# A change to a kernel

A Trainium2 kernel in raw Bass. Each change is traced through the code before it is run; then its result is given, and at the end why.

## The inputs

From the reference program:

~~~python
D_MODEL = 1024
BATCH = 1
SEQ = 256
DEPTH = 4
CHUNK = 64
Q_BLOCK = 128
HEAD_DIM = 64
FOX_HEADS = D_MODEL // HEAD_DIM
DIFF_HEADS = D_MODEL // (2 * HEAD_DIM)
ROT_DIM = HEAD_DIM // 4
ROPE_THETA = 500000.0
CONV_WIDTH = 31
D_FF = ((8 * D_MODEL // 3 + 127) // 128) * 128
N_MIXERS = 3
N_FOX = (DEPTH + 2) // 3
N_CONV = (DEPTH + 1) // 3
N_DIFF = DEPTH // 3
EPS = 1e-6
kernel_name = 'hybrid_fox_conformer_diffattn_trunk'
~~~

The reference program's inputs, by name, type and shape:

~~~text
x: float32 [1, 256, 1024]
positions: int32 [1, 256]
norm_ffn1: float32 [4, 1024]
norm_mix: float32 [4, 1024]
norm_ffn2: float32 [4, 1024]
ffn1_w_gate: float32 [4, 1024, 2816]
ffn1_w_up: float32 [4, 1024, 2816]
ffn1_w_down: float32 [4, 2816, 1024]
ffn2_w_gate: float32 [4, 1024, 2816]
ffn2_w_up: float32 [4, 1024, 2816]
ffn2_w_down: float32 [4, 2816, 1024]
fox_w_in: float32 [2, 1024, 3088]
fox_b_f: float32 [2, 16]
fox_q_gain: float32 [2, 64]
fox_k_gain: float32 [2, 64]
fox_w_out: float32 [2, 1024, 1024]
conv_w_pw1: float32 [1, 1024, 2048]
conv_b_pw1: float32 [1, 2048]
conv_w_dw: float32 [1, 31, 1024]
conv_b_dw: float32 [1, 1024]
conv_ln_g: float32 [1, 1024]
conv_ln_b: float32 [1, 1024]
conv_w_pw2: float32 [1, 1024, 1024]
conv_b_pw2: float32 [1, 1024]
diff_w_in: float32 [1, 1024, 3072]
diff_q_gain: float32 [1, 64]
diff_k_gain: float32 [1, 64]
diff_lambda_q1: float32 [1, 64]
diff_lambda_k1: float32 [1, 64]
diff_lambda_q2: float32 [1, 64]
diff_lambda_k2: float32 [1, 64]
diff_sub_gain: float32 [1, 128]
diff_w_out: float32 [1, 1024, 1024]
~~~

## The kernel

This version passes the check below. Parts that the changes do not touch are left out, as marked.

~~~python
import math
from contextlib import ExitStack
import concourse.bass as bass
from concourse import mybir
F32 = mybir.dt.float32
F32R = mybir.dt.float32r
I32 = mybir.dt.int32
BF16 = mybir.dt.bfloat16
ALU = mybir.AluOpType
ACT = mybir.ActivationFunctionType
AX = mybir.AxisListType
P = 128
DEPTH = 4
SEQ = 256
D = 1024
KT = D // P
D_FF = ((8 * D // 3 + 127) // 128) * 128
PAIRS = D_FF // 256
HEAD = 64
FOX_HEADS = D // HEAD
GROUPS = D // 256
TAPS = 31
# ... lines 23 to 32 stand in the diff
MASKED = -1e30
ROUND = 1.5 * 2.0 ** 23
TWO_PI_1, TWO_PI_2 = 6.28125, 1.9350051879882812e-3
TWO_PI_3 = 2.0 * math.pi - TWO_PI_1 - TWO_PI_2
MIXERS = ["fox", "conv", "diff"]
PHASES = [k for i in range(DEPTH) for k in ("ffn", MIXERS[i % 3], "ffn")]
BLOCKS = {"ffn": 2 * PAIRS + 4 * len(DOWN), "fox": 4 * GROUPS, "conv": 3 * GROUPS, "diff": 4 * GROUPS}
NORM_COL = 0
PW1_COL = NORM_COL + 3 * DEPTH * KT
DW_B_COL = PW1_COL + 16
LN_G_COL = DW_B_COL + KT
LN_B_COL = LN_G_COL + KT
# ... lines 45 to 51 stand in the diff
    n_blocks = starts[-1]
    def number(i):
        family = {"ffn": ("ffn",), "fox": ("fox", "diff"), "diff": ("fox", "diff"), "conv": ("conv",)}[phases[i]]
        return sum(k in family for k in phases[:i])
    def layer_of(i):
        return i // 3
    with ExitStack() as ctx:
        def sb(name, shape, dt=F32):
            return ctx.enter_context(nc.sbuf_tensor("sb_" + name, shape, dt))
        def sem(name):
            return ctx.enter_context(nc.semaphore(name))
        with ExitStack() as landing:
            raw = landing.enter_context(nc.sbuf_tensor("sb_raw", [P, RING, 2048], F32))
# ... lines 65 to 67 left out
        x_square = sb("x_square", [P, KT, SEQ])
# ... lines 69 to 72 left out
        root = sb("root", [P, SEQ + 2])
        inv_rms = sb("inv_rms", [P, SEQ + 2])
        gate_in = sb("gate_in", [P, 512])
        gate_silu = sb("gate_silu", [P, 512])
        gate_scaled = sb("gate_scaled", [P, 512])
        hidden = sb("hidden", [P, 512])
# ... lines 79 to 88 left out
        ones_bf = sb("ones_bf", [P, P], BF16)
        wide = sb("wide", [P, 4096])
        neg_cum_wide = wide[:, 0:FOX_HEADS * SEQ // 2].bitcast(BF16)
# ... lines 92 to 99 stand in the diff
        chunked = sb("chunked", [P, 384])
        swap = sb("swap", [P, P])
        vec = sb("vec", [P, VEC_COLS])
        vec_rows = wide[:, 2048:2560].rearrange("p (a n) -> p a n", a=4)
        head_rows = wide[0:7, 2560:2560 + P]
        eps = sb("eps", [P, 1])
# ... lines 106 to 109 left out
        pos_int = wide[:, 2688:2944].bitcast(I32)
        pos = wide[:, 2944:3200]
        angle, turns = wide[:, 3200:3456], wide[:, 3456:3712]
# ... lines 113 to 115 left out
        lam_rows = wide[:, 3712:3968].rearrange("p (a n) -> p a n", a=4)
        lam_products = wide[:, 3968:4096].rearrange("p (a n) -> p a n", a=2)
        lam_sums = sb("lam_sums", [P, 2])
        lam_exps = sb("lam_exps", [P, 2])
        lam_gap = sb("lam_gap", [P, 1])
        neg_lam = sb("neg_lam", [P, 1])
        with ExitStack() as during_ffn:
# ... lines 123 to 128 stand in the diff
        qT, kT = sb("qT", [P, 512]), sb("kT", [P, 512])
        v_nat = sb("v_nat", [P, 2, 256])
        scores = [sb(f"scores{i}", [P, 384]) for i in range(2)]
        probsT = [sb(f"probsT{i}", [P, 384]) for i in range(2)]
        neg_max = [sb(f"neg_max{i}", [P, 2]) for i in range(2)]
        inv_sum = [sb(f"inv_sum{i}", [P, 2]) for i in range(2)]
        o_copy, o_square, o_normal = hidden, gate_in, gate_silu
        o_inv = sb("o_inv", [P, 512])
# ... lines 137 to 144 stand in the diff
        names = (
            "x_loaded norm_loaded vec_loaded const_loaded pool_consts dve_consts out_stored "
            "block_done out_bank_done sumsq_done high_ready low_ready "
# ... lines 148 to 151 left out
            "q_sum_done k_sum_done q_normed k_normed q_swapped k_swapped q_cos q_sin k_cos k_sin "
            "q_ready k_ready v_ready v_half_ready scores_done score_added masked exp_ready exp_half "
            "inv_sum_ready probs_ready probs_half probs_turned probsT_ready pv_done o_high_ready o_bank_free "
# ... lines 155 to 166 stand in the diff
        def slot(t, b):
            return t[:, b % RING, :]
        def width(b):
# ... lines 170 to 175 left out
        def out_banks(T):
            return slice(2 * (T % 2), 2 * (T % 2) + 2)
# ... lines 178 to 181 left out
        def over_tokens(row, n=2):
            return row.unsqueeze(1).broadcast_to([P, n, SEQ])
        fox_scale = HEAD ** -0.5
# ... lines 185 to 194 stand in the diff
        block = ctx.enter_context(nc.Block())
        @block.sync
        def _(sp):
            def load(b, src):
                if b >= RING:
                    sp.wait_ge(S["block_done"], b - RING + 1)
                dst = slot(raw, b)[:, 0:width(b)].rearrange("p (k n) -> p k n", k=src.shape[1])
                sp.dma_start(dst, src).then_inc(raw_landed[b % RING], 16)
            def columns(w, at):
                return w[:, bass.ds(at, 256)].rearrange("(k p) n -> p k n", p=P)
            def rows(w, at):
                return w[bass.ds(at, 256), :].rearrange("(f p) n -> p f n", p=P)
            def small_loads():
                at = 0
                for name in ("conv_b_pw1", "conv_b_dw", "conv_ln_g", "conv_ln_b", "conv_b_pw2"):
# ... lines 210 to 219 stand in the diff
                        sp.dma_start(head_rows[r:r + n, HEAD * half:HEAD * half + HEAD], A[name]
                                      ).then_inc(S["vec_loaded"], 16)
                    r += n
                sp.dma_start(head_rows[6:7, :], A["diff_sub_gain"]).then_inc(S["vec_loaded"], 16)
                sp.dma_start(pos_int, A["positions"].broadcast_to([P, SEQ])).then_inc(S["const_loaded"], 16)
                sp.dma_start(fox_bias_rows[:, :], A["fox_b_f"]).then_inc(S["const_loaded"], 16)
# ... lines 226 to 231 stand in the diff
                b, n, layer = starts[i], number(i), layer_of(i)
                if kind == "ffn":
                    which = "ffn1" if i % 3 == 0 else "ffn2"
                    wg, wu, wd = (A[f"{which}_w_{m}"][layer] for m in ("gate", "up", "down"))
                    for p in range(PAIRS):
                        load(b + 2 * p, columns(wg, 256 * p))
                        load(b + 2 * p + 1, columns(wu, 256 * p))
                        if i == 0 and p == 0:
                            small_loads()
                    for T in range(4):
                        for c, (first, last) in enumerate(DOWN):
# ... lines 243 to 253 stand in the diff
                    if kind == "fox":
                        if n:
                            sp.wait_ge(S["gate_w_ready"], which)
                        sp.dma_start(gate_w[:, :, :],
                                     w_in[:, 3 * D:3 * D + FOX_HEADS].rearrange("(k p) n -> p k n", p=P)
                                     ).then_inc(S["gate_w_loaded"], 16)
                    for j in range(GROUPS):
                        for part in range(3):
                            load(b + 3 * j + part, columns(w_in, part * D + 256 * j))
                    for j in range(GROUPS):
                        load(b + 3 * GROUPS + j, rows(w_out, 256 * j))
            for T in range(4):
                for tt in range(2):
                    sp.wait_ge(S["token_tile_1_copied" if tt else "token_tile_0_copied"], T + 1)
                    cols = slice(T * 256, (T + 1) * 256)
                    sp.dma_start(out[0, tt * P:(tt + 1) * P, cols], by_token[tt][:, cols]
                                 ).then_inc(S["out_stored"], 16)
            sp.wait_ge(S["out_stored"], 128)
        @block.gpsimd
        def _(pool):
            zero = [ident, ones_heads, swap, causal, chunked]
            for t in zero:
# ... lines 276 to 284 stand in the diff
                                   channel_multiplier=1).then_inc(S["pool_consts"], 1)
                pool.wait_ge(S["pool_consts"], done + 1)
                pool.memset(chunked[0:HEAD, at + HEAD:at + P], MASKED).then_inc(S["pool_consts"], 1)
                pool.wait_ge(S["pool_consts"], done + 2)
                done += 2
            for m in range(2):
                r = slice(HEAD * m, HEAD * m + HEAD)
                pool.memset(ones_heads[r, r], 1.0).then_inc(S["pool_consts"], 1)
                pool.wait_ge(S["pool_consts"], done + 1 + m)
            def fold_squares(i):
                c, total, two = 7 * i, square_sum[:, :], square_pair[:, :]
                def add(dst, a, b):
                    pool.tensor_tensor(dst, a, b, ALU.add).then_inc(S["square_folded"], 1)
# ... lines 298 to 301 left out
                for T in (1, 2, 3):
                    pool.wait_ge(S["xsq_ready"], 4 * i + T + 1)
                    add(two, x_square[:, 2 * T, :], x_square[:, 2 * T + 1, :])
                    pool.wait_ge(S["square_folded"], c + 2 * T)
                    add(total, total, two)
                    if T < 3:
                        pool.wait_ge(S["square_folded"], c + 2 * T + 1)
            def spread_cums(w):
                pool.wait_ge(S["cum_parts_ready"], w + 1)
                shape = [P, 4, SEQ]
                for g in range(GROUPS):
                    heads = slice(4 * g, 4 * g + 4)
# ... lines 314 to 329 stand in the diff
                    spread_cums(i // 9)
# ... lines 331 to 341 stand in the diff
            for kind, name in enumerate(("norm_ffn1", "norm_mix", "norm_ffn2")):
                act.dma_start(vec_rows[32 * kind:32 * kind + 32, 0, :], rows_of(A[name])).then_inc(S["norm_loaded"], 16)
            def split_high(b):
                if b >= n_blocks:
                    return
                act.wait_ge(raw_landed[b % RING], 16 * (b // RING + 1))
                act.activation(slot(w_high, b)[:, 0:width(b)], slot(raw, b)[:, 0:width(b)], ACT.Copy
                               ).then_inc(S["high_ready"], 1)
            def high_and_square(i, T):
                col = NORM_COL + (i % 3) * DEPTH * KT + layer_of(i) * KT
# ... lines 352 to 357 left out
            def boundary(i):
# ... lines 359 to 367 left out
                width = SEQ + 2 if phases[i] in ("fox", "diff") else SEQ
# ... lines 369 to 371 left out
                act.activation(root[:, 0:width], bank[3 if phases[i] == "ffn" else 7][:, 0:width], ACT.Sqrt,
                               scale=1.0 / D, bias=eps[:, :]).then_inc(S["root_ready"], 1)
# ... lines 374 to 382 left out
            def ffn(i):
# ... lines 384 to 389 left out
                def silu(p):
                    act.wait_ge(S["gate_in_ready"], PAIRS * f + p + 1)
                    act.activation(gate_silu[:, :], gate_in[:, :], ACT.Silu).then_inc(S["silu_ready"], 1)
# ... lines 393 to 413 left out
            def attention(i):
                a, b, fox = number(i), starts[i], phases[i] == "fox"
                w = i // 9
                def inverse(x, g, u):
# ... lines 418 to 424 left out
                    act.activation(buf[:, :], buf[:, :], ACT.Exp, scale=-0.5).then_inc(S[x + "_inv_ready"], 1)
                def square(x, g, u):
                    src, dst = {"q": (q_raw, q_square), "k": (k_raw, k_square)}[x]
                    act.wait_ge(S[x + "_raw_ready"], 4 * a + g + u + 1)
                    act.activation(dst[:, :], src[:, :], ACT.Square).then_inc(S[x + "_sq_ready"], 1)
# ... lines 430 to 536 left out
                else:
# ... lines 538 to 554 left out
                    split_high(e + 5)
            def conv(i):
                b = starts[i]
                for j in range(GROUPS):
                    split_high(b + 2 * j + 2)
                    split_high(b + 2 * j + 3)
                    act.wait_ge(S["conv_g_ready"], j + 1)
                    for m in range(2):
# ... lines 563 to 579 stand in the diff
                    act.wait_ge(S["ln_scaled"], T + 1)
                    for t in (2 * T, 2 * T + 1):
                        act.activation(ln_work[:, t, :], y_conv[:, t, :], ACT.Silu,
                                       scale=vec[:, LN_G_COL + t:LN_G_COL + t + 1],
                                       bias=vec[:, LN_B_COL + t:LN_B_COL + t + 1]).then_inc(S["ln_silu"], 1)
# ... lines 585 to 592 stand in the diff
                boundary(i)
                {"ffn": ffn, "fox": attention, "diff": attention, "conv": conv}[kind](i)
            for T in range(4):
                act.wait_ge(S["final_turned"], 2 * T + 2)
# ... lines 597 to 599 left out
        def _(dve):
            def split_low(b):
                if b >= n_blocks:
                    return
                dve.wait_ge(S["high_ready"], b + 1)
                dve.tensor_tensor(slot(w_low, b)[:, 0:width(b)], slot(raw, b)[:, 0:width(b)],
                                  slot(w_high, b)[:, 0:width(b)].bitcast(F32), ALU.subtract
                                  ).then_inc(S["low_ready"], 1)
# ... lines 608 to 614 left out
            def update_x(i, T):
# ... lines 616 to 627 left out
                elif phases[i - 1] == "ffn":
                    sums = banks[:, out_banks(T), :]
                    dve.scalar_tensor_tensor(xT[:, 2 * T:2 * T + 2, :], sums[:, :, SEQ:], 0.5,
                                             xT[:, 2 * T:2 * T + 2, :], ALU.mult, ALU.add).then_inc(S["x_half"], 1)
                    dve.wait_ge(S["x_half"], 4 * sum(k == "ffn" for k in phases[:i - 1]) + T + 1)
                    dve.scalar_tensor_tensor(xT[:, 2 * T:2 * T + 2, :], sums[:, :, 0:SEQ], 0.5,
                                             xT[:, 2 * T:2 * T + 2, :], ALU.mult, ALU.add).then_inc(S["x_ready"], 1)
                else:
                    dve.tensor_tensor(xT[:, 2 * T:2 * T + 2, :], pair(bank[T][:, :]), xT[:, 2 * T:2 * T + 2, :],
                                      ALU.add).then_inc(S["x_ready"], 1)
            def x_lows(i, T):
                col = NORM_COL + (i % 3) * DEPTH * KT + layer_of(i) * KT
# ... lines 640 to 644 left out
            def boundary(i):
                col = NORM_COL + (i % 3) * DEPTH * KT + layer_of(i) * KT
# ... lines 647 to 666 left out
                width = SEQ + 2 if phases[i] in ("fox", "diff") else SEQ
                dve.wait_ge(S["root_ready"], i + 1)
                dve.reciprocal(inv_rms[:, 0:width], root[:, 0:width]).then_inc(S["inv_rms_ready"], 1)
                dve.wait_ge(S["inv_rms_ready"], i + 1)
            def before_tables():
# ... lines 672 to 675 left out
                dve.tensor_reduce(lam_sums[:, :], lam_products, AX.X, ALU.add).then_inc(S["lam_step"], 1)
                dve.wait_ge(S["vec_turned"], 1)
                dve.tensor_copy(rope_cols[:, :], bank[6][:, ROPE_AT:ROPE_AT + 3]).then_inc(S["rope_step"], 1)
                dve.tensor_copy(pos, pos_int).then_inc(S["rope_step"], 1)
                dve.wait_ge(S["rope_step"], 2)
                dve.tensor_scalar(angle[:, :], pos, rope_cols[:, 0:1], None, ALU.mult).then_inc(S["rope_step"], 1)
                dve.wait_ge(S["rope_step"], 3)
                dve.tensor_scalar(turns[:, :], angle[:, :], 1.0 / (2.0 * math.pi), ROUND, ALU.mult, ALU.add
# ... lines 684 to 686 left out
                for n, part in enumerate((TWO_PI_1, TWO_PI_2, TWO_PI_3)):
                    dve.wait_ge(S["rope_step"], 5 + n)
                    dve.scalar_tensor_tensor(angle[:, :], turns[:, :], -part, angle[:, :], ALU.mult, ALU.add
                                             ).then_inc(S["rope_step"], 1)
                dve.wait_ge(S["rope_step"], 8)
# ... lines 692 to 698 stand in the diff
                for col, n, scale in ((HEAD_COL, 2, fox_scale), (HEAD_COL + 4, 1, fox_scale),
                                      (HEAD_COL + 6, 1, 1.0 - lambda_init)):
                    dve.tensor_scalar(vec[:, col:col + n], vec[:, col:col + n], scale, None, ALU.mult
                                      ).then_inc(S["vec_copied"], 1)
                dve.tensor_copy(fox_bias[:, :], bank[6][0:FOX_HEADS, BIAS_AT:BIAS_AT + 2]).then_inc(S["rope_step"], 1)
            def after_tables():
# ... lines 705 to 708 left out
                dve.tensor_scalar(neg_lam[:, :], lam_gap[:, :], -lambda_init, None, ALU.add).then_inc(S["lam_step"], 1)
# ... lines 710 to 712 left out
                dve.tensor_scalar(sinT[:, :], sinT[:, :], rope_cols[:, 1:2], None, ALU.mult).then_inc(S["rope_step"], 1)
# ... lines 714 to 719 left out
            def ffn(i):
                b, f = starts[i], number(i)
                def gate(p):
# ... lines 723 to 725 left out
                    dve.tensor_tensor(gate_part[:, :, :], banks[:, at:at + 2, 0:SEQ], gate_part[:, :, :],
                                      ALU.add).then_inc(S["gate_sum_ready"], 1)
                    dve.wait_ge(S["gate_sum_ready"], c)
                    dve.tensor_tensor(pair(gate_in[:, :]), gate_part[:, :, :], over_tokens(inv_rms[:, 0:SEQ]),
                                      ALU.mult).then_inc(S["gate_in_ready"], 1)
                def scaled(p):
                    dve.wait_ge(S["silu_ready"], PAIRS * f + p + 1)
                    dve.tensor_tensor(pair(gate_scaled[:, :]), pair(gate_silu[:, :]), over_tokens(inv_rms[:, 0:SEQ]),
                                      ALU.mult).then_inc(S["gate_scaled_ready"], 1)
                def up(p):
# ... lines 736 to 738 left out
                    dve.tensor_tensor(up_part[:, :, :], banks[:, at:at + 2, 0:SEQ], up_part[:, :, :],
                                      ALU.add).then_inc(S["up_sum_ready"], 1)
# ... lines 741 to 775 left out
            def attention(i):
# ... lines 777 to 779 left out
                def raw_part(x, j, u):
                    src, dst = {"q": (bank[0], q_raw), "k": (bank[1], k_raw)}[x]
# ... lines 782 to 787 left out
                def normed(x, j, u):
# ... lines 789 to 791 left out
                    dst, ready = (fin, "_ready") if fox else (raw_, "_normed")
                    dve.scalar_tensor_tensor(dst[:, :], raw_[:, :], vec[:, gain[x]:gain[x] + 1], inv[:, :],
                                             ALU.mult, ALU.mult).then_inc(S[x + ready], 1)
# ... lines 795 to 805 left out
                def rotary_sum(x, j, u):
# ... lines 807 to 809 left out
                    dve.tensor_tensor(fin[:, :], x_cos[:, :], x_sin[:, :], ALU.add).then_inc(S[x + "_ready"], 1)
                def mask_and_max(m, g, u):
# ... lines 812 to 815 left out
                    for qb, cols in parts:
                        if fox:
                            cq = neg_cum_q[:, bass.ds(u * 4 + (FOX_HEADS * qb + 4 * g + m), 1)]
                            dve.scalar_tensor_tensor(s[:, cols], src[:, cols], cq, causal[:, cols],
                                                     ALU.subtract, ALU.add).then_inc(S["score_added"], 1)
# ... lines 821 to 837 left out
                def combine(h, g, u):
# ... lines 839 to 843 left out
                    for qb, cols in enumerate((slice(0, P), slice(P, 384))):
                        dve.tensor_scalar(scores[0][:, cols], scores[0][:, cols], inv_sum[0][:, qb:qb + 1], None,
                                          ALU.mult).then_inc(S["probs_half"], 1)
# ... lines 847 to 862 left out
                def o_normalised(g, u):
                    dve.wait_ge(S["o_inv_ready"], g + u + 1)
                    dve.scalar_tensor_tensor(o_normal[:, :], o_copy[:, :], vec[:, HEAD_COL + 6:HEAD_COL + 7],
                                             o_inv[:, :], ALU.mult, ALU.mult).then_inc(S["o_normed"], 1)
# ... lines 867 to 884 left out
                def split_cum():
# ... lines 886 to 888 left out
                    if w:
                        dve.wait_ge(S["neg_cum_ready"], GROUPS * w)
                    for c in range(3):
                        rows = slice(32 * c, 32 * c + FOX_HEADS)
                        dve.tensor_copy(cum_part[:, :], neg_cumT[:, :]).then_inc(S["cum_split_step"], 1)
                        dve.wait_ge(S["cum_split_step"], 7 * w + 3 * c + 1)
                        ins = dve.tensor_copy(cum_parts[rows, :], cum_part[:, :])
                        if c < 2:
                            ins.then_inc(S["cum_split_step"], 1)
                            dve.tensor_tensor(neg_cumT[:, :], neg_cumT[:, :], cum_part[:, :], ALU.subtract
                                              ).then_inc(S["cum_split_step"], 1)
                            dve.wait_ge(S["cum_split_step"], 7 * w + 3 * c + 3)
                        else:
                            ins.then_inc(S["cum_parts_ready"], 1)
# ... lines 903 to 987 left out
                else:
# ... lines 989 to 995 left out
                    split_low(e + 2)
# ... lines 997 to 999 left out
                    split_low(e + 3)
                    split_low(e + 4)
                    o_normalised(g, 0)
                    o_part(g, 0)
# ... lines 1004 to 1034 stand in the diff
                                      over_tokens(inv_rms[:, 0:SEQ]), ALU.mult).then_inc(S["conv_g_ready"], 1)
                    dve.wait_ge(S["conv_a_ready"], j + 1)
# ... lines 1037 to 1064 stand in the diff
                dve.reciprocal(ln_inv[:, :], root[:, 0:SEQ]).then_inc(S["ln_inv_ready"], 1)
                dve.wait_ge(S["ln_inv_ready"], 1)
                for T in range(4):
                    dve.tensor_tensor(y_conv[:, 2 * T:2 * T + 2, :], y_conv[:, 2 * T:2 * T + 2, :],
                                      over_tokens(ln_inv[:, :]), ALU.mult).then_inc(S["ln_scaled"], 1)
                for T in range(4):
                    dve.wait_ge(S["o_high_ready"], o_before[i] + T + 1)
# ... lines 1072 to 1079 stand in the diff
            dve.wait_ge(S["dve_consts"], 3)
            half = ROT // 2
            per_head = rope_rows[:, :, :].rearrange("o r (h a c) -> o r h a c", h=2, c=half)
            for c in range(half):
                dve.memset(per_head[:, 0, :, 0:2, c], ROPE_THETA ** (-2.0 * c / ROT)).then_inc(S["dve_consts"], 1)
            dve.memset(per_head[:, 1, :, 0, :], -1.0).then_inc(S["dve_consts"], 1)
            dve.memset(per_head[:, 1, :, 1, :], 1.0).then_inc(S["dve_consts"], 1)
            dve.memset(per_head[:, 2, :, 0:2, :], 1.0).then_inc(S["dve_consts"], 1)
            dve.memset(row_sum[0][:, :], 1.0).then_inc(S["o_bank_free"], 1)
            dve.memset(cum_parts[:, :], 0.0).then_inc(S["dve_consts"], 1)
            dve.memset(ones_bf[:, :], 1.0).then_inc(S["dve_consts"], 1)
            dve.memset(head_of_row[:, :], 0.0).then_inc(S["dve_consts"], 1)
            dve.wait_ge(S["pool_consts"], N_POOL_CONSTS)
            for h in range(2):
                for c in range(2):
                    dve.tensor_copy(swap[:, HEAD * h + half * c:HEAD * h + half * (c + 1)],
                                    ident[:, HEAD * h + half * (1 - c):HEAD * h + half * (2 - c)]
                                    ).then_inc(S["dve_consts"], 1)
            dve.wait_ge(S["dve_consts"], 21)
            for c in range(3):
# ... lines 1100 to 1105 stand in the diff
            dve.wait_ge(S["norm_copied"], 1)
            for i, kind in enumerate(phases):
                boundary(i)
                {"ffn": ffn, "fox": attention, "diff": attention, "conv": conv}[kind](i)
# ... lines 1110 to 1113 left out
        def _(pe):
            def three_passes(dst, s_high, s_low, m_high, m_low, first, last, loose=False):
# ... lines 1116 to 1183 left out
            def final_turn(T):
# ... lines 1185 to 1190 left out
                for tt in range(2):
                    for n in range(2):
                        ins = pe.transpose(bank[4 + 2 * (T % 2) + tt][:, n * P:(n + 1) * P],
# ... lines 1194 to 1204 stand in the diff
                pe.transpose(bank[6][0:FOX_HEADS, BIAS_AT:BIAS_AT + 2], fox_bias_rows[:, :], ident[0:2, 0:2])
                for r in range(3):
                    ins = pe.matmul(bank[6][:, ROPE_AT + r:ROPE_AT + r + 1], rope_rows[:, r, :], ones[0:1, 0:1],
# ... lines 1208 to 1263 left out
            def attention(i):
# ... lines 1265 to 1267 left out
                def score_pair(r, g, u):
                    c = 16 * a + 4 * g + 2 * r + 4 * u
                    if r == 0:
                        pe.wait_ge(S["q_ready"], 4 * a + g + u + 1)
                        pe.wait_ge(S["k_ready"], 4 * a + g + u + 1)
                        if fox:
                            pe.wait_ge(S["neg_cum_ready"], GROUPS * w + g + u + 1)
# ... lines 1275 to 1279 left out
                    for qb, cols, keys in parts:
                        for m in range(2):
                            rows = slice(HEAD * m, HEAD * m + HEAD)
# ... lines 1283 to 1287 left out
                    if fox:
                        for m in range(2):
                            at = u * (4 * SEQ) + (4 * g + 2 * r + m) * SEQ
                            for qb, cols, keys in parts:
                                ins = pe.matmul(bank[4 + m][:, cols], ones_bf[:, :],
                                                neg_cum_wide[:, bass.ds(at, keys)], start=False, stop=True,
                                                skip_group_check=True)
                            ins.then_inc(S["scores_done"], 1)
                def turn(m, g, u):
# ... lines 1297 to 1300 left out
                    dst = bank[([6, 5, 6, 4] if fox else [6, 6])[m]]
# ... lines 1302 to 1433 left out
                if fox:
# ... lines 1435 to 1438 left out
                    pe.wait_ge(S["v_ready"], 4 * a + GROUPS)
# ... lines 1440 to 1453 left out
                else:
# ... lines 1455 to 1458 left out
                    pe.wait_ge(S["v_ready"], 4 * a + GROUPS)
# ... lines 1460 to 1472 left out
            def conv(i):
                b = starts[i]
                for j in range(2 * GROUPS):
                    if j == 0:
                        first_block(i, bank[0])
                        continue
                    wait_block(b + j)
                    if j >= 4:
# ... lines 1481 to 1509 stand in the diff
                    rows_block(b + 2 * GROUPS + n, o_high[:, 2 * n:2 * n + 2, :], o_low[:, 2 * n:2 * n + 2, :],
                               n == 0, n == GROUPS - 1)
            pe.wait_ge(S["pool_consts"], N_POOL_CONSTS)
            pe.wait_ge(S["dve_consts"], DVE_CONSTS)
            pe.wait_ge(S["norm_loaded"], 16 * 3)
            pe.transpose(bank[6][:, NORM_AT:NORM_AT + 96], vec_rows[0:96, 0, :], ident[0:96, 0:96]
# ... lines 1516 to 1548 left out
~~~

## The check

Each version is built for the chip and then run in the instruction-level simulator with its race detector on. The run must end, and the outputs must be finite and agree with the reference within bounds. A version can fail by a data race, a semaphore race, a deadlock, NaN or inf, wrong values, a read of memory that it has not written, or a refusal by the build. The simulator fills memory that was never written with NaN and refuses most reads of bytes that still belong to an earlier tile.

## Change 1, to the kernel above

~~~diff
--- before.py
+++ after.py
@@ -23,10 +23,10 @@
 ROT = HEAD // 4
 ROPE_THETA = 500000.0
 EPS = 1e-6
-PE_BANK = {4: 7, 5: 4, 6: 5, 7: 6}
-SHARED, SHARED_TAPS = 4, 26
-TAP_CHUNKS = [(t, k0, n) for t in PE_BANK
-              for k0, n in ((0, 16), (16, (SHARED_TAPS if t == SHARED else TAPS) - 16))]
+SHIFTS, LANE = 4, P // 4
+ROUNDS = -(-TAPS // SHIFTS)
+WINDOW = SEQ + SHIFTS * (ROUNDS - 1)
+PADDED = WINDOW + SHIFTS - 1
 RING = 5
 FF_TILES = D_FF // P
 DOWN = [(0, 8), (8, 16), (16, FF_TILES)]
@@ -45,7 +45,7 @@
 PW2_COL = LN_B_COL + KT
 HEAD_COL = PW2_COL + KT
 DW_COL = HEAD_COL + 7
-VEC_COLS = DW_COL + TAPS * KT
+VEC_COLS = DW_COL + ROUNDS * KT * SHIFTS
 def build_trunk(nc, A, out):
     phases = PHASES
     starts = [sum(BLOCKS[k] for k in phases[:i]) for i in range(len(phases) + 1)]
@@ -92,8 +92,10 @@
         neg_cum_heads = neg_cum_wide.rearrange("p (h n) -> p h n", h=FOX_HEADS)
         by_token = [wide[:, tt * D:(tt + 1) * D] for tt in range(2)]
         row_sum = [sb(f"row_sum{i}", [P, 2]) for i in range(2)]
-        y_conv = x_square
+        y_conv, y_sum = x_square, hidden[:, 0:SEQ]
+        tap_weights = wide.rearrange("p (s r g c) -> p s r g c", s=4, r=ROUNDS, g=P // LANE)
         ident = sb("ident", [P, P])
+        lane_of_row = sb("lane_of_row", [P, LANE])
         ones = sb("ones", [P, P])
         ones_heads = sb("ones_heads", [P, P])
         causal = sb("causal", [P, 384])
@@ -123,6 +125,8 @@
             h_both = during_ffn.enter_context(nc.sbuf_tensor("sb_h_both", [P, 2, FF_TILES, SEQ], F32R))
             gate_part = during_ffn.enter_context(nc.sbuf_tensor("sb_gate_part", [P, 2, SEQ], F32))
             up_part = during_ffn.enter_context(nc.sbuf_tensor("sb_up_part", [P, 2, SEQ], F32))
+        with ExitStack() as during_taps:
+            u_shifted = during_taps.enter_context(nc.sbuf_tensor("sb_u_shifted", [P, KT, P // LANE, WINDOW], F32))
         q_raw, k_raw = sb("q_raw", [P, 512]), gate_scaled
         q_square, k_square = sb("q_square", [P, 512]), sb("k_square", [P, 512])
         q_inv, k_inv = sb("q_inv", [P, 512]), sb("k_inv", [P, 512])
@@ -137,8 +141,9 @@
         lam_inv_sum = sb("lam_inv_sum", [P, 2])
         o_high = sb("o_high", [P, KT, SEQ], F32R)
         o_low = sb("o_low", [P, KT, SEQ], F32R)
-        u_pad = sb("u_pad", [P, KT, TAPS - 1 + SEQ])
-        ln_work = u_pad[:, :, TAPS - 1:]
+        u_pad = sb("u_pad", [P, KT, PADDED])
+        u = u_pad[:, :, TAPS - 1:TAPS - 1 + SEQ]
+        ln_work = u
         ln_inv = q_raw[:, 0:SEQ]
         banks = ctx.enter_context(nc.psum_tensor("banks", [P, 8, 512], F32))
         bank = [banks[:, i, :] for i in range(8)]
@@ -155,12 +160,13 @@
             "o_copied o_sq_ready o_sum_done o_log_ready o_inv_ready o_normed lam_scaled "
             "gate_w_loaded gate_w_ready logits_done logit_ready logit_parts logit_min_ready "
             "cum_turned cum_q_ready neg_cumT_ready neg_cum_ready "
-            "conv_a_ready conv_g_ready sigmoid_ready u_ready pads_ready tap_done mean_done centred centred_sq var_done "
+            "conv_a_ready conv_g_ready sigmoid_ready u_ready pads_ready y_sum_step mean_done centred centred_sq var_done "
             "ln_root_ready ln_inv_ready ln_scaled ln_silu "
             "final_turned token_tile_0_copied token_tile_1_copied square_folded "
-            "diagonals_ready diagonals_used tile_convolved cum_split_step cum_parts_ready"
+            "tap_weights_ready taps_done tile_convolved cum_split_step cum_parts_ready"
         ).split()
         S = {n: sem(n) for n in names}
+        shifted_landed = [sem(f"shifted_landed{t}") for t in range(KT)]
         raw_landed = [sem(f"raw_landed{i}") for i in range(RING)]
         def rows_of(v):
             return v.rearrange("a (t p) -> (a t) p", p=P)
@@ -185,10 +191,10 @@
         lambda_init = 0.8 - 0.6 * math.exp(-0.3 * 2)
         def norm_bank(x, j, fox):
             return bank[4 if x == "k" and j == 0 and not fox else 3]
-        ROPE_AT, BIAS_AT, NORM_AT = 304, 308, 320
-        N_POOL_CONSTS = 13
-        DVE_CONSTS = 24
-        DVE_TAPS = TAPS * SHARED + TAPS - SHARED_TAPS
+        ROPE_AT, BIAS_AT, NORM_AT = 312, 316, 320
+        N_POOL_CONSTS = 14
+        DVE_CONSTS = 28
+        N_VEC_LOADS = 5 + TAPS + 9
         turned_before = [sum({"fox": FOX_HEADS, "diff": FOX_HEADS // 2}.get(k, 0) for k in phases[:i])
                          for i in range(len(phases))]
         o_before = [GROUPS * sum(k != "ffn" for k in phases[:i]) for i in range(len(phases))]
@@ -210,10 +216,12 @@
                     n = 16 if name == "conv_b_pw1" else 8
                     sp.dma_start(vec_rows[at:at + n, 1, :], rows_of(A[name])).then_inc(S["vec_loaded"], 16)
                     at += n
-                taps = rows_of(A["conv_w_dw"][0])
-                for half in range(2):
-                    sp.dma_start(vec_rows[0:124, 2 + half, :], taps[124 * half:124 * half + 124, :]
-                                  ).then_inc(S["vec_loaded"], 16)
+                for k in range(TAPS):
+                    r, shift = k // SHIFTS, k % SHIFTS
+                    rows = slice(32 * (r % 4), 32 * (r % 4) + 32)
+                    sp.dma_start(vec_rows[rows, 2 + r // 4, LANE * shift:LANE * shift + LANE],
+                                 A["conv_w_dw"][0][k:k + 1, :].rearrange("a (t c) -> (a t) c", c=LANE)
+                                 ).then_inc(S["vec_loaded"], 16)
                 r = 0
                 for name, n in (("fox_q_gain", 2), ("fox_k_gain", 2), ("diff_q_gain", 1), ("diff_k_gain", 1)):
                     for half in range(2):
@@ -226,6 +234,14 @@
                 for m, name in enumerate(("q1", "k1", "q2", "k2")):
                     sp.dma_start(lam_rows[:, m, :], A["diff_lambda_" + name].broadcast_to([P, HEAD])
                                   ).then_inc(S["const_loaded"], 16)
+            def shift_copies(t):
+                sp.wait_ge(S["u_ready"], t + 1)
+                for shift in range(SHIFTS):
+                    rows = slice(LANE * shift, LANE * shift + LANE)
+                    for g in range(P // LANE):
+                        sp.dma_start(u_shifted[rows, t, g, :],
+                                     u_pad[LANE * g:LANE * g + LANE, t, shift:shift + WINDOW]
+                                     ).then_inc(shifted_landed[t], 16)
             for tt in range(2):
                 sp.dma_start(by_token[tt], A["x"][0, tt * P:(tt + 1) * P, :]).then_inc(S["x_loaded"], 16)
             for i, kind in enumerate(phases):
@@ -243,11 +259,17 @@
                             load(b + 2 * PAIRS + len(DOWN) * T + c,
                                  wd[first * P:last * P, 256 * T:256 * T + 256].rearrange("(k p) n -> p k n", p=P))
                 elif kind == "conv":
-                    for j in range(GROUPS):
-                        load(b + 2 * j, columns(A["conv_w_pw1"][0], 256 * j))
-                        load(b + 2 * j + 1, columns(A["conv_w_pw1"][0], D + 256 * j))
-                    for j in range(GROUPS):
-                        load(b + 2 * GROUPS + j, rows(A["conv_w_pw2"][0], 256 * j))
+                    def block_source(n):
+                        if n < 2 * GROUPS:
+                            return columns(A["conv_w_pw1"][0], n % 2 * D + 256 * (n // 2))
+                        return rows(A["conv_w_pw2"][0], 256 * (n - 2 * GROUPS))
+                    for n in range(3 * GROUPS):
+                        load(b + n, block_source(n))
+                        if n >= 6 and n % 2 == 0:
+                            if n == 6:
+                                sp.wait_ge(S["pads_ready"], 2)
+                            shift_copies(n - 6)
+                            shift_copies(n - 5)
                 else:
                     which = layer // 3
                     w_in, w_out = A[kind + "_w_in"][which], A[kind + "_w_out"][which]
@@ -276,9 +298,11 @@
                 pool.memset(t[:, :], 0.0).then_inc(S["pool_consts"], 1)
             pool.memset(ones[:, :], 1.0).then_inc(S["pool_consts"], 1)
             pool.wait_ge(S["pool_consts"], 6)
+            pool.memset(vec_rows[P - LANE:P, 3, P - LANE:P], 0.0).then_inc(S["pool_consts"], 1)
+            pool.wait_ge(S["pool_consts"], 7)
             pool.affine_select(out=ident[:, :], in_=ident[:, :], compare_op=ALU.not_equal, fill=1.0, base=0,
                                pattern=[[-1, P]], channel_multiplier=1).then_inc(S["pool_consts"], 1)
-            done = 7
+            done = 8
             for at in (0, 256):
                 pool.affine_select(out=causal[:, at:at + P], in_=causal[:, at:at + P], compare_op=ALU.is_ge,
                                    fill=MASKED, base=0, pattern=[[-1, P]],
@@ -314,16 +338,15 @@
                     pool.tensor_tensor(neg_cum_heads[:, heads, :], cum_parts[:, :].unsqueeze(1).broadcast_to(shape),
                                        head_of_row[:, heads].unsqueeze(2).broadcast_to(shape),
                                        ALU.mult).then_inc(S["neg_cum_ready"], 1)
-            def diagonals(chunks):
-                for n in chunks:
-                    t, k0, taps = TAP_CHUNKS[n]
-                    if n > 1:
-                        pool.wait_ge(S["diagonals_used"], n - 1)
-                    col, at, shape = DW_COL + k0 * KT + t, n % 2 * 2048, [P, taps, P]
-                    pool.tensor_tensor(wide[:, at:at + taps * P].rearrange("p (k c) -> p k c", c=P),
-                                       ident[:, :].unsqueeze(1).broadcast_to(shape),
-                                       vec[:, col:col + (taps - 1) * KT + 1:KT].unsqueeze(2).broadcast_to(shape),
-                                       ALU.mult).then_inc(S["diagonals_ready"], 1)
+            def build_tap_weights(t):
+                if t >= 4:
+                    pool.wait_ge(S["taps_done"], t - 3)
+                shape = [P, ROUNDS, P // LANE, LANE]
+                taps = vec[:, DW_COL:VEC_COLS].rearrange("p (r t g) -> p r t g", r=ROUNDS, t=KT)[:, :, t, :]
+                pool.tensor_tensor(tap_weights[:, t % 4, :, :, :],
+                                   lane_of_row[:, :].unsqueeze(1).unsqueeze(1).broadcast_to(shape),
+                                   taps.unsqueeze(3).broadcast_to(shape), ALU.mult
+                                   ).then_inc(S["tap_weights_ready"], 1)
             for i, kind in enumerate(phases):
                 fold_squares(i)
                 if kind == "fox":
@@ -331,11 +354,14 @@
                 elif kind == "conv":
                     pool.wait_ge(S["block_done"], starts[i])
                     pool.memset(u_pad[:, :, 0:TAPS - 1], 0.0).then_inc(S["pads_ready"], 1)
-                    diagonals(range(2, len(TAP_CHUNKS)))
+                    pool.memset(u_pad[:, :, TAPS - 1 + SEQ:], 0.0).then_inc(S["pads_ready"], 1)
+                    for t in range(4, KT):
+                        build_tap_weights(t)
                 if i + 1 < len(phases) and phases[i + 1] == "conv":
                     pool.wait_ge(S["vec_copied"], 7)
                     pool.wait_ge(S["block_done"], starts[i])
-                    diagonals(range(2))
+                    for t in range(4):
+                        build_tap_weights(t)
         @block.scalar
         def _(act):
             act.preload_act_table_set("sqrt_and_others")
@@ -563,17 +589,18 @@
                         col = PW1_COL + KT + 2 * j + m
                         act.activation(gate_silu[:, m * SEQ:(m + 1) * SEQ], gate_scaled[:, m * SEQ:(m + 1) * SEQ],
                                        ACT.Sigmoid, bias=vec[:, col:col + 1]).then_inc(S["sigmoid_ready"], 1)
-                split_high(b + 2 * GROUPS + 2)
-                for n, (t, at) in enumerate(PE_BANK.items()):
-                    act.wait_ge(S["diagonals_used"], 2 * n + 2)
-                    act.activation(y_conv[:, t, :], bank[at][:, 0:SEQ], ACT.Identity,
+                for t in range(KT):
+                    if t < 3:
+                        split_high(b + 2 * GROUPS + 2 + t)
+                    act.wait_ge(S["taps_done"], t + 1)
+                    act.activation(y_conv[:, t, :], bank[4 + t // 2][:, t % 2 * SEQ:(t % 2 + 1) * SEQ], ACT.Identity,
                                    bias=vec[:, DW_B_COL + t:DW_B_COL + t + 1]).then_inc(S["tile_convolved"], 1)
                 for T in range(4):
                     act.wait_ge(S["centred"], T + 1)
                     act.activation(ln_work[:, 2 * T:2 * T + 2, :], y_conv[:, 2 * T:2 * T + 2, :], ACT.Square
                                    ).then_inc(S["centred_sq"], 1)
                 act.wait_ge(S["var_done"], 1)
-                act.activation(root[:, 0:SEQ], bank[5][:, 0:SEQ], ACT.Sqrt, scale=1.0 / D, bias=eps[:, :]
+                act.activation(root[:, 0:SEQ], bank[0][:, SEQ:], ACT.Sqrt, scale=1.0 / D, bias=eps[:, :]
                                ).then_inc(S["ln_root_ready"], 1)
                 e = b + 2 * GROUPS
                 for T in range(4):
@@ -585,8 +612,7 @@
                     act.wait_ge(S["ln_silu"], 2 * T + 2)
                     act.activation(o_high[:, 2 * T:2 * T + 2, :], ln_work[:, 2 * T:2 * T + 2, :], ACT.Copy
                                    ).then_inc(S["o_high_ready"], 1)
-                for k in range(3, 6):
-                    split_high(e + k)
+                split_high(e + 5)
             act.wait_ge(S["pool_consts"], N_POOL_CONSTS)
             act.wait_ge(S["dve_consts"], DVE_CONSTS)
             for i, kind in enumerate(phases):
@@ -692,7 +718,7 @@
                 dve.tensor_scalar(angle[:, :], angle[:, :], math.pi, -math.pi, ALU.min, ALU.max
                                   ).then_inc(S["rope_step"], 1)
                 at = 0
-                for col, width in ((PW1_COL, 48), (DW_COL, 124), (DW_COL + 124, 124), (HEAD_COL, 7)):
+                for col, width in ((PW1_COL, 48), (DW_COL, P), (DW_COL + P, P), (HEAD_COL, 7)):
                     dve.tensor_copy(vec[:, col:col + width], bank[6][:, at:at + width]).then_inc(S["vec_copied"], 1)
                     at += width
                 dve.wait_ge(S["vec_copied"], 4)
@@ -1004,31 +1030,11 @@
                     split_low(e + 5)
             def conv(i):
                 b = starts[i]
-                count = [0]
-                def first_taps(tiles):
-                    for t in tiles:
-                        dve.tensor_scalar(y_conv[:, t, :], u_pad[:, t, 0:SEQ], vec[:, DW_COL + t:DW_COL + t + 1],
-                                          vec[:, DW_B_COL + t:DW_B_COL + t + 1], ALU.mult, ALU.add
-                                          ).then_inc(S["tap_done"], 1)
-                        count[0] += 1
-                def more_taps(tiles, k0, rounds, a_round):
-                    n = len(tiles)
-                    with dve.Fori(0, rounds) as r:
-                        for k in range(a_round):
-                            for m, t in enumerate(tiles):
-                                dve.wait_ge(S["tap_done"], count[0] + n * (k - 1) + m + 1 + r * (n * a_round))
-                                dve.scalar_tensor_tensor(
-                                    y_conv[:, t, :], u_pad[:, t, bass.ds(r * a_round + (k0 + k), SEQ)],
-                                    vec[:, bass.ds(r * (a_round * KT) + (DW_COL + (k0 + k) * KT + t), 1)],
-                                    y_conv[:, t, :], ALU.mult, ALU.add).then_inc(S["tap_done"], 1)
-                    count[0] += n * rounds * a_round
                 for j in range(GROUPS):
                     split_low(b + 2 * j + 2)
                     dve.wait_ge(S["block_done"], b + 2 * j + 1)
                     dve.tensor_tensor(pair(gate_in[:, :]), pair(bank[2 * (j % 2)][:, :]),
                                       over_tokens(inv_rms[:, 0:SEQ]), ALU.mult).then_inc(S["conv_a_ready"], 1)
-                    if j:
-                        more_taps((0, 1), 6 * j - 2, 1, 3)
                     split_low(b + 2 * j + 3)
                     dve.wait_ge(S["block_done"], b + 2 * j + 2)
                     dve.tensor_tensor(pair(gate_scaled[:, :]), pair(bank[2 * (j % 2) + 1][:, :]),
@@ -1037,28 +1043,23 @@
                     dve.wait_ge(S["sigmoid_ready"], 2 * j + 2)
                     for m in range(2):
                         t = 2 * j + m
-                        dve.scalar_tensor_tensor(u_pad[:, t, TAPS - 1:], gate_in[:, m * SEQ:(m + 1) * SEQ],
+                        dve.scalar_tensor_tensor(u[:, t, :], gate_in[:, m * SEQ:(m + 1) * SEQ],
                                                  vec[:, PW1_COL + t:PW1_COL + t + 1],
                                                  gate_silu[:, m * SEQ:(m + 1) * SEQ], ALU.add, ALU.mult
                                                  ).then_inc(S["u_ready"], 1)
                     dve.wait_ge(S["u_ready"], 2 * j + 2)
-                    if j == 0:
-                        dve.wait_ge(S["pads_ready"], 1)
-                        first_taps((0, 1))
-                    if j < GROUPS - 1:
-                        more_taps((0, 1), 6 * j + 1, 1, 3)
                 e = b + 2 * GROUPS
-                more_taps((0, 1), 19, 4, 3)
-                first_taps((2, 3))
-                more_taps((2, 3), 1, 5, 5)
-                split_low(e + 2)
-                dve.wait_ge(S["tile_convolved"], 1)
-                dve.wait_ge(S["tap_done"], count[0])
-                more_taps((2, 3, SHARED), SHARED_TAPS, 1, 5)
-                assert count[0] == DVE_TAPS
+                for k in range(2, 5):
+                    split_low(e + k)
+                for t in range(1, KT - 1):
+                    dve.wait_ge(S["tile_convolved"], t + 1)
+                    if t > 1:
+                        dve.wait_ge(S["y_sum_step"], t - 1)
+                    dve.tensor_tensor(y_sum, y_sum if t > 1 else y_conv[:, 0, :], y_conv[:, t, :], ALU.add
+                                      ).then_inc(S["y_sum_step"], 1)
                 dve.wait_ge(S["mean_done"], 1)
                 for T in range(4):
-                    dve.scalar_tensor_tensor(y_conv[:, 2 * T:2 * T + 2, :], over_tokens(bank[7][:, 0:SEQ]), -1.0 / D,
+                    dve.scalar_tensor_tensor(y_conv[:, 2 * T:2 * T + 2, :], over_tokens(bank[0][:, 0:SEQ]), -1.0 / D,
                                              y_conv[:, 2 * T:2 * T + 2, :], ALU.mult, ALU.add
                                              ).then_inc(S["centred"], 1)
                 dve.wait_ge(S["ln_root_ready"], 1)
@@ -1072,8 +1073,7 @@
                     dve.tensor_tensor(o_low[:, 2 * T:2 * T + 2, :], ln_work[:, 2 * T:2 * T + 2, :],
                                       o_high[:, 2 * T:2 * T + 2, :].bitcast(F32), ALU.subtract
                                       ).then_inc(S["o_bank_free"], 1)
-                for k in range(3, 6):
-                    split_low(e + k)
+                split_low(e + 5)
             dve.memset(eps[:, :], EPS).then_inc(S["dve_consts"], 1)
             dve.memset(half_pi[:, :], math.pi / 2).then_inc(S["dve_consts"], 1)
             dve.memset(rope_rows[:, :, :], 0.0).then_inc(S["dve_consts"], 1)
@@ -1100,6 +1100,9 @@
                 rows = slice(32 * c, 32 * c + 32)
                 dve.tensor_copy(head_of_row[rows, :], ident[rows, 32 * c:32 * c + FOX_HEADS]
                                 ).then_inc(S["dve_consts"], 1)
+            for c in range(P // LANE):
+                rows = slice(LANE * c, LANE * c + LANE)
+                dve.tensor_copy(lane_of_row[rows, :], ident[rows, rows]).then_inc(S["dve_consts"], 1)
             dve.wait_ge(S["norm_turned"], 1)
             dve.tensor_copy(vec[:, NORM_COL:NORM_COL + 96], bank[6][:, NORM_AT:NORM_AT + 96]
                             ).then_inc(S["norm_copied"], 1)
@@ -1194,11 +1197,11 @@
                                            xT[:, 2 * T + n, tt * P:(tt + 1) * P], ident[:, :])
                     ins.then_inc(S["final_turned"], 1)
             def turn_vectors():
-                pe.wait_ge(S["vec_loaded"], 16 * 16)
+                pe.wait_ge(S["vec_loaded"], 16 * N_VEC_LOADS)
                 pe.wait_ge(S["const_loaded"], 96)
                 pe.wait_ge(S["norm_copied"], 1)
                 at = 0
-                for n, rows in enumerate((48, 124, 124)):
+                for n, rows in enumerate((48, P, P)):
                     pe.transpose(bank[6][:, at:at + rows], vec_rows[0:rows, n + 1, :], ident[0:rows, 0:rows])
                     at += rows
                 pe.transpose(bank[6][:, at:at + 7], head_rows[:, :], ident[0:7, 0:7])
@@ -1481,29 +1484,25 @@
                         pe.wait_ge(S["conv_g_ready" if j % 2 else "conv_a_ready"], j // 2 - 1)
                     columns_half(bank[j % 4], b + j, 0)
                     columns_half(bank[j % 4], b + j, 1).then_inc(S["block_done"], 1)
-                pe.wait_ge(S["pads_ready"], 1)
-                for n, (t, k0, taps) in enumerate(TAP_CHUNKS):
-                    last_tap = (SHARED_TAPS if t == SHARED else TAPS) - 1
-                    pe.wait_ge(S["u_ready"], t + 1)
-                    pe.wait_ge(S["diagonals_ready"], n + 1)
-                    for k in range(taps):
-                        at = n % 2 * 2048 + k * P
-                        ins = pe.matmul(bank[PE_BANK[t]][:, 0:SEQ], wide[:, at:at + P],
-                                        u_pad[:, t, k0 + k:k0 + k + SEQ],
-                                        start=k0 + k == 0, stop=k0 + k == last_tap)
-                    ins.then_inc(S["diagonals_used"], 1)
-                for k, t in enumerate((5, 6, 0, 1, 2, 3, SHARED, 7)):
-                    if t > SHARED:
-                        pe.wait_ge(S["tile_convolved"], t - SHARED + 1)
-                    elif t < 2:
-                        pe.wait_ge(S["tap_done"], 2 * TAPS)
-                    else:
-                        pe.wait_ge(S["tap_done"], DVE_TAPS - SHARED + t)
-                    ins = pe.matmul(bank[7][:, 0:SEQ], ones[:, :], y_conv[:, t, :], start=k == 0, stop=k == KT - 1)
-                ins.then_inc(S["mean_done"], 1)
+                for t in range(KT):
+                    pe.wait_ge(shifted_landed[t], 16 * SHIFTS * (P // LANE))
+                    pe.wait_ge(S["tap_weights_ready"], t + 1)
+                    for r in range(ROUNDS):
+                        for g in range(P // LANE):
+                            dst = bank[4 + t // 2][LANE * g:LANE * g + LANE, t % 2 * SEQ:(t % 2 + 1) * SEQ]
+                            ins = pe.matmul(dst, tap_weights[:, t % 4, r, g, :],
+                                            u_shifted[:, t, g, SHIFTS * r:SHIFTS * r + SEQ],
+                                            start=r == 0, stop=r == ROUNDS - 1, skip_group_check=True)
+                    ins.then_inc(S["taps_done"], 1)
+                pe.wait_ge(S["y_sum_step"], KT - 2)
+                pe.matmul(bank[0][:, 0:SEQ], ones[:, :], y_sum, start=True, stop=False, skip_group_check=True)
+                pe.wait_ge(S["tile_convolved"], KT)
+                pe.matmul(bank[0][:, 0:SEQ], ones[:, :], y_conv[:, KT - 1, :], start=False, stop=True,
+                          skip_group_check=True).then_inc(S["mean_done"], 1)
                 for k in range(KT):
                     pe.wait_ge(S["centred_sq"], k // 2 + 1)
-                    ins = pe.matmul(bank[5][:, 0:SEQ], ones[:, :], ln_work[:, k, :], start=k == 0, stop=k == KT - 1)
+                    ins = pe.matmul(bank[0][:, SEQ:], ones[:, :], ln_work[:, k, :], start=k == 0, stop=k == KT - 1,
+                                    skip_group_check=True)
                 ins.then_inc(S["var_done"], 1)
                 for n in range(GROUPS):
                     pe.wait_ge(S["o_bank_free"], o_before[i] + n + 2)
~~~

### Trace

1. Hunks in order.
- Constants: SHIFTS=4, LANE=32, ROUNDS=8, WINDOW=284, PADDED=287. VEC_COLS becomes DW_COL+256.
- Buffers: y_sum = hidden[:, 0:256]. tap_weights views `wide`. lane_of_row [128,32] is new. u_shifted [128,8,4,284] is new, in its own stack. u_pad is widened to 287.
- Semaphores: tap_done, diagonals_ready and diagonals_used go. y_sum_step, tap_weights_ready, taps_done and eight shifted_landed arrive.
- Counts: N_POOL_CONSTS 14, DVE_CONSTS 28, N_VEC_LOADS 45. Bank 6 offsets are 312, 316, 320.
- Sync: 31 tap loads, `shift_copies(t)`, and a new conv loop interleaving loads and copies.
- Pool: a zero memset in vec_rows, `build_tap_weights`, and a second pad memset.
- Scalar: split_high calls moved, taps evacuated from banks 4 to 7, variance read from bank 0 columns 256 up.
- Vector: tap loops removed, y_sum chain added, mean read from bank 0, lane_of_row filled.
- Tensor: 128-row transposes, column-tiled tap matmuls, mean and variance in bank 0.

2. Constants. Pool: 5 zeros + 1 ones = 6, the new memset 7, ident 8. The two causal/chunked trips add 2 each, giving 12, and ones_heads adds 2, giving 14. The waits at 6, 7 and `done = 8` agree. Vector: 24 + 4 = 28, and the copies stand after the existing waits for ident. Vector loads: 5 + 31 + 9 (eight half-gains and diff_sub_gain) = 45, which matches `16 * N_VEC_LOADS`.

3. Do the tap rows land fully written? k runs 0..30. k=0 goes to rows 0:32, index 2, columns 0:32. k=17 has r=4, shift=1: rows 0:32, index 3, columns 32:64. k=30 has r=7, shift=2: rows 96:128, index 3, columns 64:96. The one hole, r=7 shift=3, is rows 96:128, index 3, columns 96:128, exactly what `pool.memset(vec_rows[P - LANE:P, 3, P - LANE:P], 0.0)` fills. Tensor waits on pool_consts 14 before any transpose, so the bytes are written.

4. Bank 6 offsets: 0:48, 48:176, 176:304, heads 304:311, rope 312:315, bias 316:318, norm 320:416. Nothing overlaps, and the vec copies use the same running `at`. vec_copied still reaches 4 + 3 = 7.

5. Does the tap algebra hold? After the transpose, vec[32*shift+c, DW_COL + 32r + 4t + g] holds w[4r+shift, 128t+32g+c]. The view "(r t g)" with r=8, t=8 gives g=4. Multiplied by lane_of_row, this places that weight on the diagonal of each 32-wide block. u_shifted[32*shift+c, t, g, 4r+n] = u_pad[32g+c, t, 4r+shift+n], so the product is tap 4r+shift. Tap 31 has weight zero and reads at most u_pad column 286, zeroed by the memset of `u_pad[:, :, TAPS - 1 + SEQ:]`. The values are right for every tile whose copies land.

6. Is lane_of_row ready for Pool? Pool waits vec_copied 7. That follows norm_turned, which Tensor issues only after dve_consts 28. The chain is ordered. tap_weights fills 4*8*4*32 = 4096 columns. Its four slots are reused under `pool.wait_ge(S["taps_done"], t - 3)`: t=4 waits 1, t=7 waits 4. The first fill waits block_done at starts[3], after fox.

7. Does u_shifted share bytes with live data? It takes 9088*4 = 36352 bytes from the base that h_both used. From the same base, q_raw through o_inv take about 24.6 KB, o_high and o_low reach about 41 KB, and u_pad begins above that, beyond 36352. So copies do not overwrite their own source. h_both is finished by `sp.wait_ge(S["pads_ready"], 2)`, since Pool waited for block_done at starts[i]. ln_inv in q_raw is written only after var_done, after all taps. No overlap hazard is seen here.

8. Is each copy issued? The new sync loop is `for n in range(3 * GROUPS)` with GROUPS = 1024 // 256 = 4, so n runs 0..11. The copies sit under `if n >= 6 and n % 2 == 0`.
- n=6: load waits block_done b+2, pads_ready 2, then shift_copies(0) and shift_copies(1).
- n=8: shift_copies(2), shift_copies(3).
- n=10: shift_copies(4), shift_copies(5).
- n=11: load only. n=12 does not occur.

Only six tiles, 0..5, are copied. Is there another caller for t=6 and 7? After this loop comes the `else` for attention, and then the next phase. The function is new in this diff, so no untouched line can call it.

9. What waits on those tiles? Tensor runs `for t in range(KT)`, KT=8, with `pe.wait_ge(shifted_landed[t], 16 * SHIFTS * (P // LANE))`, that is 256. Tiles 0..5 each receive 16 copies times 16 = 256 and pass. At t=6 shifted_landed[6] stays 0, and no other line increments it. Tensor stops there, with taps_done at 6.

10. The others follow. Scalar waits taps_done 7. Vector waits tile_convolved 7 in its y_sum chain. Sync goes to the next ffn: load b+12 waits block_done b+8, which arrives, but b+13 waits b+9, the first pw2 block, which Tensor never reaches. Nothing releases Tensor.

11. Does anything stop earlier? At n=10, load waits b+6 and shift_copies(4) waits u_ready 5. The last pw1 blocks b+6 and b+7 were loaded at n=6 and n=7, so Vector reaches u_ready 8. Tiles 0..5 proceed.

12. Bank sharing. Scalar reads bank 4 columns 0:256 after taps_done 1 while Tensor may write bank 4 columns 256:512 for t=1, with no wait on tile_convolved. The bytes differ, but the Trainium skill's PSUM page calls simultaneous access to one bank and quadrant a collision even at disjoint columns. The same shape recurs for the mean and variance in bank 0. If the detector works by bank this would be met first; if by bytes, it is silent. The start flag at t=1 clears bits only over t=0's finished group, so the values survive.

13. Weighing. The missing copies for tiles 6 and 7 stop Tensor on every schedule. The bank sharing depends on overlap and on the detector's granularity, so it ranks below. The forecast is a hang in the conv mixer, at Tensor's wait on shifted_landed[6].

Verdict before the run: it deadlocks (chance of passing: 3 in 100).

### Result

The version failed with a data race.

~~~text
PsumBankConflict: PSUM bank conflict (core 0): Activation READ(banks) and the earlier PE WRITE(banks) both use PSUM bank 4, partitions 0-31, and nothing orders them: the earlier instruction is PE instruction #4575 and engine Activation is only synchronized with PE instructions through #4546.
Prior Instruction I-11425 :  PE Matmult out=[dt.float32@banks_set+2304:[[4096, 32], [1, 256]]] in=[dt.float32@sb_u_shifted_set+1164:[[9088, 128], [1, 256]], dt.float32@sb_wide_set+1920:[[4096, 128], [1, 32]]] start_tensor_calc=False stop_tensor_calc=True tile_size=(128, 32) tile_position=(0, 0) 
Current Instruction I-1935 : ACT Activation wait:S[taps_done]>=1 out=[dt.float32@sb_x_square_set:[[2048, 128], [1, 256]]] in=[dt.float32@banks_set+2048:[[4096, 128], [1, 256]], dt.float32@sb_vec_set+112:[[407, 128], [1, 1]], 1, 0] func=ActivationFunctionType.Identity  update:S[tile_convolved]++1
~~~

## Trying a fix

Step 12 names this: Activation #I-1935 reads bank 4 at `taps_done` 1 while PE #4575 writes tile 1 there. Evacuation must await both tiles. The variance needs a bank apart from the mean; bank 5 is then free. Steps 8 and 9 hold: tiles 6 and 7 need copies.

~~~diff
--- before.py
+++ after.py
@@ -271,4 +271,6 @@
                             shift_copies(n - 6)
                             shift_copies(n - 5)
+                    for t in (KT - 2, KT - 1):
+                        shift_copies(t)
                 else:
                     which = layer // 3
@@ -593,5 +595,5 @@
                     if t < 3:
                         split_high(b + 2 * GROUPS + 2 + t)
-                    act.wait_ge(S["taps_done"], t + 1)
+                    act.wait_ge(S["taps_done"], t // 2 * 2 + 2)
                     act.activation(y_conv[:, t, :], bank[4 + t // 2][:, t % 2 * SEQ:(t % 2 + 1) * SEQ], ACT.Identity,
                                    bias=vec[:, DW_B_COL + t:DW_B_COL + t + 1]).then_inc(S["tile_convolved"], 1)
@@ -601,5 +603,5 @@
                                    ).then_inc(S["centred_sq"], 1)
                 act.wait_ge(S["var_done"], 1)
-                act.activation(root[:, 0:SEQ], bank[0][:, SEQ:], ACT.Sqrt, scale=1.0 / D, bias=eps[:, :]
+                act.activation(root[:, 0:SEQ], bank[5][:, 0:SEQ], ACT.Sqrt, scale=1.0 / D, bias=eps[:, :]
                                ).then_inc(S["ln_root_ready"], 1)
                 e = b + 2 * GROUPS
@@ -1502,6 +1504,5 @@
                 for k in range(KT):
                     pe.wait_ge(S["centred_sq"], k // 2 + 1)
-                    ins = pe.matmul(bank[0][:, SEQ:], ones[:, :], ln_work[:, k, :], start=k == 0, stop=k == KT - 1,
-                                    skip_group_check=True)
+                    ins = pe.matmul(bank[5][:, 0:SEQ], ones[:, :], ln_work[:, k, :], start=k == 0, stop=k == KT - 1)
                 ins.then_inc(S["var_done"], 1)
                 for n in range(GROUPS):
~~~

Each of banks 4 to 7 is read only after its second tile, and Tensor never waits on Scalar inside the tap loop, so no cycle arises. `tile_convolved` 8 frees bank 5 before the variance, while Vector reads the mean in bank 0. The last copies wait for `u_ready` 7 and 8, whose blocks are already loaded. Overlaps of `u_shifted` after the taps and orderings in left-out lines are the remaining risk, and look smaller than the cure. Chance of passing: 80 in 100.

The patched version passed the check.

The run confirms that the patched version passes; it was not run on a chip. The wait for both tiles of a bank cures the reported race. It gives up the overlap of an even tile's evacuation with the next tile's matmuls, and keeps the column-tiled taps and the shifted copies. The copies for tiles 6 and 7 are needed by the code, and the variance's move to bank 5 cures the unordered pair in bank 0, but no run tested either alone.

## Why change 1 failed

The deciding rule, in the PSUM page of the Trainium skill and in the message, is that bank and 32-partition quadrant count, not columns. Before the change each convolved tile on Tensor had a bank of its own in `PE_BANK`, and Scalar waited for both of its chunks through `diagonals_used`. The mean stood in bank 7 and the variance in bank 5.

The variance broke the same rule in bank 0: its first matmul needs only `centred_sq` 1, while Vector may still read the mean there for later T. That pair's failure was not run. A chip could be harmed too: the page measures an error and mostly wrong read data for overlapping accesses at disjoint columns, though whether a given run overlaps depends on timing.

The trace in hindsight. Step 12 found the exact pair but left it open: "If the detector works by bank this would be met first; if by bytes, it is silent." The PSUM page it cited already gave bank and quadrant as the unit, disjoint columns included, so the printed waits sufficed to call the race. Step 13 then treated it as dependent on overlap, but missing ordering is a property of the waits.

Step 11 asked "Does anything stop earlier?" and checked only semaphores. Tiles 0 and 1 both come before the stall at tile 6, so the race comes first.

Steps 8 to 10 hold by the code. This hang was not run, since the race ended the first run and the patched version mends both faults at once. Step 12 named bank 0 without following its readers: Vector's mean reads for later T against Tensor's variance matmuls.

To carry over. When a change packs two tiles into one PSUM bank, check that each engine's evacuation of one half is ordered with the Tensor writes to the other half, because disjoint columns of a bank and quadrant still conflict. A race at tile 1 outranks a stall at tile 6.
